# A change to a kernel

A Trainium2 kernel in raw Bass for eight cores. Each change is traced through the code before it is run; then its result is given, and at the end why.

## The reference

~~~python
import math
import jax, jax.numpy as jnp
from jax import lax
import numpy as np
D_MODEL = 1024
BATCH = 8
SEQ = 4096
DEPTH = 2
N_MIXERS = 2
CHUNK = 128
D_FF = 2816
A_WIDTH = 2 * D_MODEL
A_GROUPS = 8
A_GROUP_DIM = A_WIDTH // A_GROUPS
B_HEADS = 4
B_QK_DIM = D_MODEL // B_HEADS
B_V_DIM = 2 * B_QK_DIM
B_V_WIDTH = B_HEADS * B_V_DIM
ROPE_BASE = 10000.0
ALPHA = float((2 * DEPTH) ** 0.25)
BETA = float((8 * DEPTH) ** -0.25)
N_A = (DEPTH + 1) // 2
N_B = DEPTH // 2
LN_EPS = 1e-5
GN_EPS = 1e-6
kernel_name = "deepnorm_macaron_gmlp_retention_hybrid"
def layer_norm(x, g, b):
    xf = x.astype(jnp.float32)
    mu = jnp.mean(xf, axis=-1, keepdims=True)
    var = jnp.mean(jnp.square(xf - mu), axis=-1, keepdims=True)
    y = (xf - mu) * lax.rsqrt(var + LN_EPS)
    return (y * g.astype(jnp.float32) + b.astype(jnp.float32)).astype(x.dtype)
def swiglu(x, w_gate, w_up, w_down):
    return (jax.nn.silu(x @ w_gate) * (x @ w_up)) @ w_down
def chunked_spatial_gating(x, w_in, ln_g, ln_b, w_s, b_s, w_out):
    B, S, _ = x.shape
    nc = S // CHUNK
    z = jax.nn.gelu(x @ w_in, approximate=False)
    u, v = jnp.split(z, 2, axis=-1)
    v = layer_norm(v, ln_g, ln_b)
    v = v.reshape(B, nc, CHUNK, A_GROUPS, A_GROUP_DIM)
    causal = jnp.tril(jnp.ones((CHUNK, CHUNK), dtype=bool))
    w = jnp.where(causal[None], w_s, jnp.zeros((), w_s.dtype)).astype(v.dtype)
    mixed = jnp.einsum('gts,bcsgd->bctgd', w, v)
    mixed = mixed + b_s.T.astype(v.dtype)[None, None, :, :, None]
    gated = u * mixed.reshape(B, S, A_WIDTH)
    return gated @ w_out
def rotary(x, pos):
    half = x.shape[-1] // 2
    inv = ROPE_BASE ** (-jnp.arange(half, dtype=jnp.float32) / half)
    ang = pos.astype(jnp.float32)[:, None] * inv[None, :]
    cos = jnp.cos(ang)[None, :, None, :].astype(x.dtype)
    sin = jnp.sin(ang)[None, :, None, :].astype(x.dtype)
    x1, x2 = x[..., :half], x[..., half:]
    return jnp.concatenate([x1 * cos - x2 * sin, x1 * sin + x2 * cos], axis=-1)
def retention(x, w_in, w_out):
    B, S, _ = x.shape
    nc = S // CHUNK
    proj = x @ w_in
    q, k, v, g = jnp.split(proj, [D_MODEL, 2 * D_MODEL, 2 * D_MODEL + B_V_WIDTH], axis=-1)
    pos = jnp.arange(S)
    q = rotary(q.reshape(B, S, B_HEADS, B_QK_DIM), pos).astype(jnp.float32)
    k = (rotary(k.reshape(B, S, B_HEADS, B_QK_DIM), pos).astype(jnp.float32)
         * (B_QK_DIM ** -0.5))
    v = v.reshape(B, S, B_HEADS, B_V_DIM).astype(jnp.float32)
    log_gamma = jnp.log1p(-jnp.exp2(-5.0 - jnp.arange(B_HEADS, dtype=jnp.float32)))
    idx = jnp.arange(CHUNK, dtype=jnp.float32)
    rel = idx[:, None] - idx[None, :]
    intra_decay = jnp.where(rel >= 0,
                            jnp.exp(log_gamma[:, None, None] * jnp.maximum(rel, 0.0)),
                            0.0)
    query_decay = jnp.exp(log_gamma[:, None] * (idx + 1.0))[None, :, :, None]
    key_decay = jnp.exp(log_gamma[:, None] * (CHUNK - 1.0 - idx))[None, :, :, None]
    chunk_decay = jnp.exp(log_gamma * CHUNK)[None, :, None, None]
    def to_chunks(t):
        return t.reshape(B, nc, CHUNK, B_HEADS, t.shape[-1]).transpose(1, 0, 3, 2, 4)
    def step(state, inp):
        qi, ki, vi = inp
        scores = jnp.einsum('bhtd,bhsd->bhts', qi, ki) * intra_decay[None]
        inner = jnp.einsum('bhts,bhsv->bhtv', scores, vi)
        cross = jnp.einsum('bhtd,bhdv->bhtv', qi, state) * query_decay
        new_state = state * chunk_decay + jnp.einsum('bhsd,bhsv->bhdv', ki * key_decay, vi)
        return new_state, inner + cross
    state0 = jnp.zeros((B, B_HEADS, B_QK_DIM, B_V_DIM), jnp.float32)
    _, y = lax.scan(step, state0, (to_chunks(q), to_chunks(k), to_chunks(v)))
    y = y.transpose(1, 0, 3, 2, 4).reshape(B, S, B_HEADS, B_V_DIM)
    mu = jnp.mean(y, axis=-1, keepdims=True)
    var = jnp.mean(jnp.square(y - mu), axis=-1, keepdims=True)
    y = ((y - mu) * lax.rsqrt(var + GN_EPS)).reshape(B, S, B_V_WIDTH).astype(x.dtype)
    return (jax.nn.silu(g) * y) @ w_out
def setup_inputs(seed: int = 0) -> dict:
    key = jax.random.key(seed)
    ks = jax.random.split(key, 16)
    f32 = jnp.float32
    nrm = lambda k, shape, scale: jax.random.normal(k, shape, f32) * scale
    x = jax.random.normal(ks[0], (BATCH, SEQ, D_MODEL), f32)
    ln_g = 1.0 + nrm(ks[1], (DEPTH, 3, D_MODEL), 0.1)
    ln_b = nrm(ks[2], (DEPTH, 3, D_MODEL), 0.02)
    ffn_w_gate = nrm(ks[3], (DEPTH, 2, D_MODEL, D_FF), D_MODEL ** -0.5)
    ffn_w_up = nrm(ks[4], (DEPTH, 2, D_MODEL, D_FF), D_MODEL ** -0.5)
    ffn_w_down = nrm(ks[5], (DEPTH, 2, D_FF, D_MODEL), BETA * D_FF ** -0.5)
    a_w_in = nrm(ks[6], (N_A, D_MODEL, 2 * A_WIDTH), D_MODEL ** -0.5)
    a_ln_g = 1.0 + nrm(ks[7], (N_A, A_WIDTH), 0.1)
    a_ln_b = nrm(ks[8], (N_A, A_WIDTH), 0.02)
    a_w_s = nrm(ks[9], (N_A, A_GROUPS, CHUNK, CHUNK), CHUNK ** -0.5)
    a_b_s = 1.0 + nrm(ks[10], (N_A, A_GROUPS, CHUNK), 0.1)
    a_w_out = nrm(ks[11], (N_A, A_WIDTH, D_MODEL), BETA * A_WIDTH ** -0.5)
    b_w_in = nrm(ks[12], (N_B, D_MODEL, 2 * D_MODEL + 2 * B_V_WIDTH), D_MODEL ** -0.5)
    b_w_out = nrm(ks[13], (N_B, B_V_WIDTH, D_MODEL), BETA * B_V_WIDTH ** -0.5)
    return {"x": x, "ln_g": ln_g, "ln_b": ln_b,
            "ffn_w_gate": ffn_w_gate, "ffn_w_up": ffn_w_up, "ffn_w_down": ffn_w_down,
            "a_w_in": a_w_in, "a_ln_g": a_ln_g, "a_ln_b": a_ln_b,
            "a_w_s": a_w_s, "a_b_s": a_b_s, "a_w_out": a_w_out,
            "b_w_in": b_w_in, "b_w_out": b_w_out}
def reference(x, ln_g, ln_b, ffn_w_gate, ffn_w_up, ffn_w_down,
              a_w_in, a_ln_g, a_ln_b, a_w_s, a_b_s, a_w_out,
              b_w_in, b_w_out):
    for i in range(DEPTH):
        f = swiglu(x, ffn_w_gate[i, 0], ffn_w_up[i, 0], ffn_w_down[i, 0])
        x = layer_norm(ALPHA * x + 0.5 * f, ln_g[i, 0], ln_b[i, 0])
        j = i // N_MIXERS
        if i % N_MIXERS == 0:
            h = chunked_spatial_gating(x, a_w_in[j], a_ln_g[j], a_ln_b[j],
                                       a_w_s[j], a_b_s[j], a_w_out[j])
        else:
            h = retention(x, b_w_in[j], b_w_out[j])
        x = layer_norm(ALPHA * x + h, ln_g[i, 1], ln_b[i, 1])
        f = swiglu(x, ffn_w_gate[i, 1], ffn_w_up[i, 1], ffn_w_down[i, 1])
        x = layer_norm(ALPHA * x + 0.5 * f, ln_g[i, 2], ln_b[i, 2])
    return x
~~~

## The kernel

This version passes the check below. Parts that the changes do not touch are left out, as marked.

~~~python
import math
from collections import deque
from contextlib import ExitStack
import numpy as np
import concourse.bass as bass
import concourse.mybir as mybir
from concourse.bass_utils import run_bass_kernel_spmd
F32 = mybir.dt.float32
BF16 = mybir.dt.bfloat16
I32 = mybir.dt.int32
AF = mybir.ActivationFunctionType
ALU = mybir.AluOpType
AX = mybir.AxisListType
D = 1024
SEQ = 4096
NB = 8
DFF = 2816
KD = D // 128
KF = DFF // 128
DEPTH = 2
ALPHA = float((2 * DEPTH) ** 0.25)
LN_EPS = 1e-5
GN_EPS = 1e-6
CELL = 256
SLOT_BYTES = 8192
NSLOT = 8
NLOW = 6
NXB = 9
T = 1024
NT = SEQ // T
NC = T // 128
NG = T // 512
GAMMAS = [1.0 - 2.0 ** (-5.0 - h) for h in range(4)]
LOG_GAMMAS = [math.log1p(-(2.0 ** (-5.0 - h))) for h in range(4)]
class Tl:
    def __init__(self, ap, space, c0, c1):
        self.ap = ap
        self.space = space
        self.c0 = c0
        self.c1 = c1
    def cells(self):
        return [(self.space, c) for c in range(self.c0, self.c1)]
class Many:
    def __init__(self, ap, parts):
        self.ap = ap
        self.parts = parts
        self.space = parts[0].space
    def cells(self):
        return [c for p in self.parts for c in p.cells()]
class Eng:
    def __init__(self, prog, name, is_pe=False):
        self.prog = prog
        self.name = name
        self.is_pe = is_pe
        self.q = []
        self.sem = prog.new_sem(name)
        self.cnt = 0
        self.known = {}
class Prog:
    def __init__(self, nc, stack):
# ... lines 61 to 73 left out
        self.arena = stack.enter_context(nc.sbuf_tensor("arena", [128, self.arena_bytes // 4], F32))
        self.sp_off = 0
        self.psum = stack.enter_context(nc.psum_tensor("ps", [128, 8, 512], F32))
    def new_sem(self, name):
        h = self.stack.enter_context(self.nc.semaphore("s%d_%s" % (len(self.sems), name)))
        self.sems.append(h)
        return len(self.sems) - 1
    def alloc(self, nbytes):
        nbytes = (nbytes + CELL - 1) // CELL * CELL
        off = self.sp_off
        self.sp_off += nbytes
        self.hwm = max(getattr(self, "hwm", 0), self.sp_off)
        assert self.sp_off <= self.arena_bytes, "arena overflow %d" % self.sp_off
        return off
    def view(self, off, nelem, dt):
        esz = 4 if dt in (F32, I32) else 2
        nb = nelem * esz
        assert off % 4 == 0 and nb % 4 == 0
        ap = self.arena[:, off // 4:(off + nb) // 4]
        if dt != F32:
            ap = ap.bitcast(dt)
        return Tl(ap, "sb", off // CELL, (off + nb + CELL - 1) // CELL)
    def tile(self, nelem, dt):
        esz = 4 if dt in (F32, I32) else 2
        return self.view(self.alloc(nelem * esz), nelem, dt)
    def sub(self, tl, lo, hi, dt):
        esz = 4 if dt in (F32, I32) else 2
        base = tl.c0 * CELL
        return Tl(tl.ap[:, lo:hi], "sb", (base + lo * esz) // CELL, (base + hi * esz + CELL - 1) // CELL)
    def bank(self, b, lo=0, hi=512):
        return Tl(self.psum[:, b, lo:hi], "ps", b, b + 1)
    def op(self, eng, fn, reads=(), writes=(), signal=True, dma_sem=None):
        deps = {}
        cells = self.cells
        ps_reads = [t for t in reads if t.space == "ps"]
        if ps_reads:
            reads = [t for t in reads if t.space != "ps"]
            writes = list(writes) + ps_reads
        for t in reads:
            for c in t.cells():
                st = cells.get(c)
                if st is not None and st[0] is not None:
                    s, v = st[0]
                    if deps.get(s, 0) < v:
                        deps[s] = v
        for t in writes:
            for c in t.cells():
                st = cells.get(c)
                if st is not None:
                    if st[0] is not None:
                        s, v = st[0]
                        if deps.get(s, 0) < v:
                            deps[s] = v
                    for s, v in st[1].items():
                        if deps.get(s, 0) < v:
                            deps[s] = v
        waits = []
        for s, v in deps.items():
            if eng.is_pe and s in self.pe_sems:
                continue
            if eng.known.get(s, 0) >= v:
                continue
            eng.known[s] = v
            waits.append((s, v))
        if dma_sem is not None:
            self.dma_cnt[dma_sem] = self.dma_cnt.get(dma_sem, 0) + 16
            evt = (dma_sem, self.dma_cnt[dma_sem])
            inc = (dma_sem, 16)
        else:
            evt = (eng.sem, eng.cnt + 1)
            if signal:
                eng.cnt += 1
                inc = (eng.sem, 1)
            else:
                inc = None
        for t in reads:
            for c in t.cells():
                st = cells.get(c)
                if st is None:
                    st = cells[c] = [None, {}]
                if st[1].get(evt[0], 0) < evt[1]:
                    st[1][evt[0]] = evt[1]
        for t in writes:
            for c in t.cells():
                cells[c] = [evt, {}]
        eng.q.append((waits, fn, inc))
        return evt
    def emit(self):
        nc = self.nc
        sems = self.sems
        def run(q):
            def body(e):
                for waits, fn, inc in q:
                    for s, v in waits:
                        e.wait_ge(sems[s], v)
                    ins = fn(e)
                    if inc is not None:
                        ins.then_inc(sems[inc[0]], inc[1])
            return body
# ... lines 173 to 178 left out
class Ring:
    def __init__(self, kern):
        P = kern.P
        self.P = P
        self.slots = kern.slots
        self.sems = [[P.new_sem("slot%d_%d" % (i, j)) for j in range(2)] for i in range(NSLOT)]
        self.free = deque(range(NSLOT))
        self.queue = deque()
        self.live = {}
        self.low_only = False
    def add(self, key, parts, low):
        self.queue.append((key, parts, low))
    def pump(self):
        P = self.P
        while self.queue:
            key, parts, low = self.queue[0]
            s = None
            for cand in self.free:
                if cand < NLOW or not (low or self.low_only):
                    s = cand
                    break
            if s is None:
                return
            self.free.remove(s)
            self.queue.popleft()
            lo = 0
            tls = []
            for j, (src, a, b) in enumerate(parts):
                part = P.sub(self.slots[s], lo, lo + a * b, BF16)
                lo += a * b
                v = part.ap.rearrange("p (a b) -> p a b", b=b)
                tl = Tl(v, "sb", part.c0, part.c1)
                P.op(P.pool, lambda e, v=v, src=src: e.dma_start(out=v, in_=src), writes=[tl], dma_sem=self.sems[s][j])
                tls.append(tl)
            self.live[key] = (s, tls)
    def get(self, key):
        return self.live[key][1]
    def slot_of(self, key):
        return self.live[key][0]
    def release(self, key):
        s, _ = self.live.pop(key)
        self.free.append(s)
        self.pump()
class Kern:
# ... lines 223 to 229 left out
        self.wg = dt("ffn_w_gate", [2, 2, D, DFF], F32, kind="ExternalInput").ap()
# ... lines 231 to 243 left out
    def mm(self, out, lhsT, rhs, start, stop, reads, signal=None, loose=False):
        P = self.P
        if signal is None:
            signal = stop
        o, l, r = out.ap, lhsT, rhs
        kw = {"skip_group_check": True} if loose else {}
        P.op(P.pe, lambda e: e.matmul(o, l, r, start=start, stop=stop, **kw), reads=reads, writes=[out], signal=signal)
    def act_fn(self, out, in_, func, bias=None, scale=None, extra_reads=(), accum=None):
        P = self.P
        kw = {}
        if bias is not None:
            kw["bias"] = bias
        if scale is not None:
            kw["scale"] = scale
        wr = [out]
        if accum is not None:
            kw["accum_out"] = accum.ap
            wr.append(accum)
        o, i = out.ap, in_.ap
        P.op(P.act, lambda e: e.activation(o, i, func, **kw), reads=[in_] + list(extra_reads), writes=wr)
    def tt(self, out, in0, in1, op):
        P = self.P
        o, a, b = out.ap, in0.ap, in1.ap
        P.op(P.dve, lambda e: e.tensor_tensor(o, a, b, op), reads=[in0, in1], writes=[out])
    def ts(self, out, in0, s1, s2, op0, op1=None, extra_reads=()):
        P = self.P
        o, a = out.ap, in0.ap
        if op1 is None:
            P.op(P.dve, lambda e: e.tensor_scalar(o, a, s1, None, op0), reads=[in0] + list(extra_reads), writes=[out])
        else:
            P.op(P.dve, lambda e: e.tensor_scalar(o, a, s1, s2, op0, op1), reads=[in0] + list(extra_reads), writes=[out])
    def stt(self, out, in0, scalar, in1, op0, op1, extra_reads=()):
        P = self.P
        o, a, b = out.ap, in0.ap, in1.ap
        P.op(P.dve, lambda e: e.scalar_tensor_tensor(o, a, scalar, b, op0, op1),
             reads=[in0, in1] + list(extra_reads), writes=[out])
    def dma(self, out, in_, sem, xpose=False):
        P = self.P
        o, i = out.ap, in_.ap
        if xpose:
            P.op(P.sp, lambda e: e.dma_start_transpose(out=o, in_=i), reads=[in_], writes=[out], dma_sem=sem)
        else:
            P.op(P.sp, lambda e: e.dma_start(out=o, in_=i), reads=[in_], writes=[out], dma_sem=sem)
    def dram(self, ap, name, c0=0, c1=1):
        return Tl(ap, "dr_" + name, c0, c1)
    def pair(self, b):
        return Tl(self.P.psum[:, b:b + 2, :], "ps", b, b + 2)
    def with_ap(self, tl, ap):
        return Many(ap, [tl])
    def small(self):
        s = self.smalls[self.small_i % len(self.smalls)]
        self.small_i += 1
        return s
    def rsqrt(self, sm, col, n):
        P = self.P
        def f(i):
            return P.sub(sm, col + i * n, col + (i + 1) * n, F32)
        def fi(i):
            t = f(i)
            return Tl(t.ap.bitcast(I32), "sb", t.c0, t.c1)
        x, y, t, w, r = f(0), f(1), f(2), f(3), f(4)
        k0, k1 = 0.703952253, 2.38924456
        k2 = 3.0 / (k0 * k0)
        k3 = 0.5 * k0 * k0 * k0
        self.ts(fi(1), fi(0), 1, None, ALU.logical_shift_right)
        self.ts(fi(1), fi(1), -1.0, float(0x5F1FFFF9), ALU.mult, ALU.add)
        for (a, b, c) in ((y, w, k1), (w, r, k2)):
            if n == 1:
                self.stt(t, a, a.ap, x, ALU.mult, ALU.mult)
            else:
                self.tt(t, a, a, ALU.mult)
                self.tt(t, t, x, ALU.mult)
            self.stt(b, t, -c, a, ALU.add, ALU.mult)
        self.ts(r, r, k3, None, ALU.mult)
        return r
# ... lines 319 to 341 left out
    def alloc_all(self):
        P = self.P
        self.xbuf = [P.tile(D, F32) for _ in range(NXB)]
        self.xT_all = P.tile(KD * T, BF16)
        self.xT_cell = self.xT_all.c0
        self.Gt = P.tile(D, F32)
        self.Bt = P.tile(D, F32)
        self.xb = [P.tile(D, BF16) for _ in range(2)]
        self.xb_i = 0
        self.a_wsT = P.tile(1024, BF16)
        self.a_bias = P.tile(2048, F32)
        self.a_gcol = P.tile(16, F32)
        self.a_bcol = P.tile(16, F32)
        self.S_off = P.alloc(16384)
        self.S = [P.view(self.S_off + h * 4096, 1024, F32) for h in range(4)]
        self.mask = P.tile(128, F32)
        self.ident = P.tile(128, F32)
        self.ones_f = P.tile(128, F32)
        self.ident16 = P.tile(128, BF16)
        self.vdec = P.tile(16, F32)
        self.epsB = P.tile(16, F32)
        self.inv = P.tile(1, F32)
        self.smalls = [P.tile(64, F32) for _ in range(6)]
# ... lines 365 to 378 left out
        self.gt_i = 0
    def xT(self, k, t0, t1):
        c = self.xT_cell + k * (T * 2 // CELL)
        return Tl(self.xT_all.ap[:, k * T + t0:k * T + t1], "sb", c + t0 * 2 // CELL, c + (t1 * 2 + CELL - 1) // CELL)
    def ws_tiles(self, specs):
        off = self.ws
        out = []
        for n, dt in specs:
            out.append(self.P.view(off, n, dt))
            off += n * (4 if dt == F32 else 2)
            off = (off + CELL - 1) // CELL * CELL
        assert off <= self.ws_end, (off, self.ws_end)
        return out
    def plan_loads(self):
        R = self.ring
# ... lines 394 to 409 left out
        for ti in range(self.ntiles):
# ... lines 411 to 427 left out
    def head(self):
        P = self.P
# ... lines 430 to 452 left out
        self.act_fn(self.inv, self.inv, AF.Exp, scale=-math.log(10000.0) / 128.0)
# ... lines 454 to 464 left out
    def load_x(self, ti, c):
        b = (ti * NC + c) % NXB
        r0 = ti * T + c * 128
        self.dma(self.xbuf[b], self.dram(self.x[r0:r0 + 128, :], "x"), self.xld_sems[b])
    def cast_x(self, c, src):
        xb = self.xb[self.xb_i % 2]
        self.xb_i += 1
        self.act_fn(xb, src, AF.Copy)
        self.xpose_x(c, xb)
    def load_gb(self, si):
        li, part = si // 3, si % 3
        for (dst, src, s) in ((self.Gt, self.ln_g, 0), (self.Bt, self.ln_b, 1)):
            ap = dst.ap.rearrange("p (o f) -> p o f", o=1)
            self.dma(self.with_ap(dst, ap), self.dram(src[li, part:part + 1, :].partition_broadcast(128), "lnp"),
                     self.gb_sems[s])
    def flush_pending(self, n=NC):
        pend, self.pending = self.pending[:n], self.pending[n:]
        for f in pend:
            f()
    def bg_step(self, n=1):
        for _ in range(n):
            if self.bg_ops:
                self.bg_ops.pop(0)()
    def dma_consts(self):
        P = self.P
        wst, bs = self.S[0], self.S[2]
        d3 = wst.ap.rearrange("p (g s) -> p g s", s=128)
        self.dma(self.with_ap(wst, d3), self.dram(self.a_w_s[0].rearrange("g t s -> t g s"), "ws"), P.new_sem("ac"))
        bsrc = self.a_b_s[0:1].rearrange("o g t -> o (g t)").partition_broadcast(128)
        self.dma(self.with_ap(bs, bs.ap.rearrange("p (o f) -> p o f", o=1)), self.dram(bsrc, "bs"), P.new_sem("ac"))
        for dst, src in ((self.a_gcol, self.a_ln_g), (self.a_bcol, self.a_ln_b)):
            d_ap = dst.ap
            s_ap = src[0].rearrange("(c p) -> p c", p=128)
            P.op(P.sp, lambda e, d_ap=d_ap, s_ap=s_ap: e.dma_start(out=d_ap, in_=s_ap, allow_slow_non_contiguous=True),
                 writes=[dst], dma_sem=P.new_sem("ac"))
    def setup_a(self):
        P = self.P
# ... lines 502 to 527 left out
    def rot_bg(self):
        PI = math.pi
        TWO_PI = 2.0 * math.pi
        C1 = 6.28125
        C2 = TWO_PI - C1
        MAGIC = 12582912.0
        a0, a1, a2, pos0 = self.S
        ops = self.bg_ops
        for ti in range(self.ntiles):
# ... lines 537 to 539 left out
            ops.append(lambda: self.ts(a1, a1, -MAGIC, None, ALU.add))
            ops.append(lambda: self.stt(a0, a1, -C1, a0, ALU.mult, ALU.add))
            ops.append(lambda: self.stt(a0, a1, -C2, a0, ALU.mult, ALU.add))
            ops.append(lambda: self.ts(a1, a0, PI, TWO_PI, ALU.is_gt, ALU.mult))
            ops.append(lambda: self.tt(a0, a0, a1, ALU.subtract))
            ops.append(lambda: self.ts(a1, a0, -PI, TWO_PI, ALU.is_lt, ALU.mult))
            ops.append(lambda: self.tt(a0, a0, a1, ALU.add))
            ops.append(lambda: self.ts(a2, a0, PI / 2.0, None, ALU.add))
            ops.append(lambda: self.ts(a1, a2, PI, TWO_PI, ALU.is_gt, ALU.mult))
            ops.append(lambda: self.tt(a2, a2, a1, ALU.subtract))
            def fin(ti=ti):
                self.act_fn(a0, a0, AF.Sin)
                self.act_fn(a2, a2, AF.Sin)
                self.dma(self.dram(self.rot[ti, 0], "rot", 2 * ti, 2 * ti + 1), a2, self.rot_sems[0])
                self.dma(self.dram(self.rot[ti, 1], "rot", 2 * ti + 1, 2 * ti + 2), a0, self.rot_sems[1])
            ops.append(fin)
    def ln_chunk(self, ti, si, c, yb, coef, eps):
        P = self.P
        z = self.xt[c]
        last = si == 5
        z3 = self.with_ap(z, z.ap.rearrange("p (b f) -> p b f", f=512))
        self.stt(z3, z3, coef, yb, ALU.mult, ALU.add)
        def rest():
            sm = self.small()
            for hf in range(2):
                o, i = sm.ap[:, hf * 6:hf * 6 + 6], z.ap[:, hf * 512:(hf + 1) * 512]
                P.op(P.dve, lambda e, o=o, i=i: e.bn_stats(o, i), reads=[z], writes=[sm])
            mv, st = sm.ap[:, 12:14], sm.ap[:, 0:12]
            P.op(P.dve, lambda e: e.bn_aggr(mv, st), reads=[sm], writes=[sm])
            x = P.sub(sm, 16, 17, F32)
            self.ts(x, P.sub(sm, 13, 14, F32), eps, None, ALU.add)
            r = self.rsqrt(sm, 16, 1)
            self.stt(z, z, sm.ap[:, 12:13], self.Gt, ALU.subtract, ALU.mult, extra_reads=[sm])
            self.stt(z, z, r.ap, self.Bt, ALU.mult, ALU.add, extra_reads=[r])
        def fin():
            if last:
                b = (ti * NC + c) % NXB
                r0 = ti * T + c * 128
                self.dma(self.dram(self.out[r0:r0 + 128, :], "out", ti * NC + c, ti * NC + c + 1), z, self.xst_sems[b])
                return
            self.cast_x(c, z)
            if si == 3:
                b = (ti * NC + c) % NXB
                self.dma(self.dram(self.xs[c * 128:(c + 1) * 128, :], "xs", c, c + 1), z, self.xst_sems[b])
        return rest, fin
    def prefetch_xT(self, ti, bufs):
        P = self.P
        for c in range(NC):
            b = c % len(bufs)
            r0 = ti * T + c * 128
            xb = bufs[b]
            P.op(P.pool, lambda e, o=xb.ap, i=self.x[r0:r0 + 128, :]: e.dma_start(out=o, in_=i), writes=[xb],
                 dma_sem=self.x16_sems[b])
            self.xpose_x(c, xb)
    def xpose_x(self, c, xb):
        parts = [self.xT(k, c * 128, (c + 1) * 128) for k in range(KD)]
        ap = self.xT_all.ap.rearrange("p (k t) -> p k t", t=T)[:, :, c * 128:(c + 1) * 128]
        self.dma(Many(ap, parts), xb, self.xp_sems[c], xpose=True)
    def cast_x_pe(self, c, src, bank):
        P = self.P
        xb = self.xb[self.xb_i % 2]
        self.xb_i += 1
        self.act_fn(xb, src, AF.Copy)
        bk = P.bank(bank)
        pb = bk.ap.bitcast(BF16)
        for k in range(KD):
            o, i_ap, idt = pb[:, k * 128:(k + 1) * 128], xb.ap[:, k * 128:(k + 1) * 128], self.ident16
            P.op(P.pe, lambda e, o=o, i_ap=i_ap: e.transpose(o, i_ap, idt.ap), reads=[xb, idt], writes=[bk],
                 signal=(k == KD - 1))
        parts = [self.xT(k, c * 128, (c + 1) * 128) for k in range(KD)]
        ap = self.xT_all.ap.rearrange("p (k t) -> p k t", t=T)[:, :, c * 128:(c + 1) * 128]
        src3 = Many(pb.rearrange("p (k t) -> p k t", t=128), [bk])
        dst = Many(ap, parts)
        P.op(P.dve, lambda e, o=dst.ap, i=src3.ap: e.tensor_copy(o, i), reads=[src3], writes=[dst])
    def down(self, ti, si, keys, nf, lhs, coef, eps, merge, c_list=tuple(range(NC)), pairs=(4, 6)):
        R = self.ring
        tiles = []
        for s, key in enumerate(keys):
            (tl,) = R.get(key)
            for f in range(4 * s, min(4 * s + 4, nf)):
                tiles.append((f, tl, f - 4 * s, key))
        groups = [[c] for c in c_list]
        if merge:
            groups = [[c] for c in c_list[:-2]] + [list(c_list[-2:])]
        for grp in groups:
            order = list(tiles)
            final = c_list[-1] in grp and c_list[-1] == NC - 1
            if len(grp) > 1:
                order.sort(key=lambda t: (R.slot_of(t[3]) >= NLOW, t[0]))
            banks = {c: self.pair(pairs[c % 2] if not (len(grp) > 1 and c == grp[1]) else 0) for c in grp}
            for i, (f, tl, fi, key) in enumerate(order):
                for c in grp:
                    b0 = banks[c].c0
                    for half in range(2):
                        self.mm(self.P.bank(b0 + half), lhs(f, c).ap, tl.ap[:, fi, half * 512:(half + 1) * 512],
                                i == 0, i == len(order) - 1, reads=[tl, lhs(f, c)])
                if final and (i == len(order) - 1 or order[i + 1][3] != key):
                    R.release(key)
            parts = [self.ln_chunk(ti, si, c, banks[c], coef, eps) for c in grp]
            for rest, fin in parts:
                rest()
            for c, (rest, fin) in zip(grp, parts):
                if si == 5:
                    fin()
                    if ti + 1 < self.ntiles:
                        self.load_x(ti + 1, c)
                elif c >= NC - 2:
                    self.pending.append(fin)
                else:
                    fin()
    def ffn(self, ti, li, j, si):
        P = self.P
        R = self.ring
        wst = self.ws_tiles([(T, BF16)] * KF + [(512, F32)] * 2)
        h, sg = wst[:KF], wst[KF:]
# ... lines 655 to 658 left out
        for (i, g) in units:
# ... lines 660 to 667 left out
            for fl in range(nfl):
# ... lines 669 to 676 left out
                self.act_fn(tmp, bg, AF.Silu)
                self.tt(P.sub(h[fc], g * 512, (g + 1) * 512, BF16), tmp, bu, ALU.mult)
                if u == 0 or u == 2:
                    self.flush_pending(1)
                if u == 2 and not (ti == 0 and si == 0):
                    self.load_gb(si)
                if ti == 0 and si == 0 and u == 16:
                    self.setup_a()
                if i >= 2:
                    self.bg_step(2)
                u += 1
            if g == NG - 1:
                for key in keys:
                    R.release(key)
        self.bg_step(1000)
        if si == 5 and ti + 1 < self.ntiles:
            self.prefetch_xT(ti + 1, self.xb + [P.view(t.c0 * CELL, D, BF16) for t in sg])
        self.down(ti, si, [base + ("d", s) for s in range(6)], KF,
                  lambda f, c: P.sub(h[f], c * 128, (c + 1) * 128, BF16), 2.0 * ALPHA, 4.0 * LN_EPS, merge=(si == 0))
    def mixer_a(self, ti, si):
        P = self.P
        R = self.ring
        R.low_only = True
        tl = self.ws_tiles([(2048, BF16)] * NC + [(2048, F32)] * 3 + [(512, F32)] * 4)
        vln, vt, ut, mt = tl[:NC], tl[NC:NC + 3], tl[NC + 3:NC + 5], tl[NC + 5:NC + 7]
        vt.append(P.view(ut[0].c0 * CELL, 2048, F32))
        wv = [R.get((ti, "av", i))[0] for i in range(4)]
        bi = 2
        vsm = {}
        def v_part(c, vg):
            nonlocal bi
            if vg == 0:
                vsm[c] = self.small()
            vtb = vt[c % 4 if c < 7 else 0]
            bk = P.bank(bi % 4)
            bi += 1
# ... lines 713 to 745 left out
        for ug in range(4):
            (wu,) = R.get((ti, "au", ug))
            for g in range(NG):
                for fl in range(4):
# ... lines 750 to 758 left out
                    for c in range(4):
                        self.mm(P.bank(bm.c0, c * 128, (c + 1) * 128), cells[c].ap,
                                self.a_wsT.ap[:, G8 * 128:(G8 + 1) * 128], True, True, reads=[cells[c], self.a_wsT],
                                signal=(c == 3))
                    u_t, m_t = ut[i % 2], mt[i % 2]
                    i += 1
                    self.act_fn(u_t, bu, AF.Gelu)
                    v3 = "p (c t) -> p c t"
                    bias = P.sub(self.a_bias, fc * 128, (fc + 1) * 128, F32)
                    bias4 = self.with_ap(bias, bias.ap.unsqueeze(1).broadcast_to([128, 4, 128]))
                    self.stt(self.with_ap(m_t, m_t.ap.rearrange(v3, t=128)), Many(bm.ap.rearrange(v3, t=128), [bm]),
                             self.a_gcol.ap[:, fc:fc + 1], bias4, ALU.mult, ALU.add, extra_reads=[self.a_gcol])
                    off0 = (vln[g * 4].c0 - vln[0].c0) * (CELL // 2)
                    allv = self.vln_ap(vln)
                    o_ap = allv[:, off0:off0 + 4 * 2048].rearrange("p (c f) -> p c f", f=2048)[:, :, fc * 128:(fc + 1) * 128]
                    self.tt(Many(o_ap, cells), self.with_ap(m_t, m_t.ap.rearrange(v3, t=128)),
                            self.with_ap(u_t, u_t.ap.rearrange(v3, t=128)), ALU.mult)
            R.release((ti, "au", ug))
        self.down(ti, si, [(ti, "ao", s) for s in range(4)], 16,
                  lambda f, c: P.sub(vln[c], f * 128, (f + 1) * 128, BF16), ALPHA, LN_EPS, merge=False)
        R.low_only = False
        R.pump()
    def vln_ap(self, vln):
        off = vln[0].c0 * CELL
        return self.P.view(off, NC * 2048, BF16).ap
    def mixer_b(self, ti, si):
        P = self.P
        R = self.ring
        R.low_only = True
        xo = [b.c0 * CELL for b in self.xt]
        cosT, sinT = P.view(xo[0], T, F32), P.view(xo[1], T, F32)
        qT = [P.view(xo[2 + 2 * p], 1024, BF16) for p in range(2)]
        kT = [P.view(xo[2 + 2 * p] + 2048, 1024, BF16) for p in range(2)]
        vv = [[P.view(xo[3 + 2 * p] + 1024 * c, 512, BF16) for c in range(4)] for p in range(2)]
        kt = [[P.view(xo[6] + 2048 * p + 1024 * hf, 512, BF16) for hf in range(2)] for p in range(2)]
        sct = [P.view(xo[7] + 1024 * p, 512, BF16) for p in range(2)]
        tl = self.ws_tiles([(T, BF16)] * 16 + [(1024, BF16)] * 2 + [(512, F32)] * 12 + [(512, BF16)] * 4)
        gT, Sbf, ta, tb, sg, ys, gk = tl[:16], tl[16:18], tl[18], tl[19], tl[20:25], tl[25:30], tl[30:34]
        gT_all = P.view(gT[0].c0 * CELL, 16 * T, BF16).ap.rearrange("p (f t) -> p f t", t=T)
        self.dma(cosT, self.dram(self.rot[ti, 0], "rot", 2 * ti, 2 * ti + 1), self.rot_sems[0])
        self.dma(sinT, self.dram(self.rot[ti, 1], "rot", 2 * ti + 1, 2 * ti + 2), self.rot_sems[1])
        if ti == 0:
            for h in range(4):
                P.op(P.dve, lambda e, s=self.S[h]: e.memset(s.ap, 0.0), writes=[self.S[h]])
        cnt = {"b": 0, "s": 0, "sg": 0, "ys": 0}
        sgs, yss, stats = {}, {}, {}
        g512 = [GAMMAS[h] ** 512 for h in range(4)]
        def bank():
            cnt["b"] += 1
            return P.bank((cnt["b"] - 1) % 4)
        def state0(u):
            h = u // 2
            self.act_fn(Sbf[cnt["s"] % 2], self.S[h], AF.Copy, scale=float(g512[h]))
        def proj(u):
            h, g, p = u // 2, u % 2, u % 2
            wq, wk = R.get((ti, "bqk", h))
            sl = slice(g * 512, (g + 1) * 512)
            cs, sn = P.sub(cosT, g * 512, (g + 1) * 512, F32), P.sub(sinT, g * 512, (g + 1) * 512, F32)
            for (w, dst) in ((wq, qT[p]), (wk, kT[p])):
                bb = []
                for hf in range(2):
                    bk = bank()
                    for k in range(KD):
                        xk = self.xT(k, g * 512, (g + 1) * 512)
                        self.mm(bk, w.ap[:, k, hf * 128:(hf + 1) * 128], xk.ap, k == 0, k == KD - 1, reads=[w, xk])
                    bb.append(bk)
                    if hf == 0:
                        yield
                d0, d1 = P.sub(dst, 0, 512, BF16), P.sub(dst, 512, 1024, BF16)
                self.tt(ta, bb[0], cs, ALU.mult)
                self.tt(tb, bb[1], sn, ALU.mult)
                self.tt(d0, ta, tb, ALU.subtract)
                self.tt(ta, bb[0], sn, ALU.mult)
                self.tt(tb, bb[1], cs, ALU.mult)
                self.tt(d1, ta, tb, ALU.add)
                if w is wk:
                    if g == 1:
                        R.release((ti, "bqk", h))
                    for hf in range(2):
                        o = kt[p][hf]
                        self.dma(self.with_ap(o, o.ap.rearrange("p (c d) -> p c d", d=128)), (d0, d1)[hf],
                                 self.kt_sems[2 * p + hf], xpose=True)
                yield
            (wv,) = R.get((ti, "bv", h))
            for c in range(4):
                bk = bank()
                for k in range(KD):
                    xk = self.xT(k, g * 512 + c * 128, g * 512 + (c + 1) * 128)
                    self.mm(bk, xk.ap, wv.ap[:, k, :], k == 0, k == KD - 1, reads=[wv, xk])
                self.act_fn(vv[p][c], bk, AF.Identity, scale=self.vdec.ap[:, h * 4 + c:h * 4 + c + 1], extra_reads=[self.vdec])
                if c == 3 and g == 1:
                    R.release((ti, "bv", h))
                yield
            bk = bank()
            for c in range(4):
                for hf in range(2):
                    a = slice(hf * 512 + c * 128, hf * 512 + (c + 1) * 128)
                    self.mm(P.bank(bk.c0, c * 128, (c + 1) * 128), kT[p].ap[:, a], qT[p].ap[:, a], hf == 0, hf == 1,
                            reads=[kT[p], qT[p]], signal=(c == 3 and hf == 1))
            v3 = "p (c t) -> p c t"
            self.tt(self.with_ap(sct[p], sct[p].ap.rearrange(v3, t=128)), Many(bk.ap.rearrange(v3, t=128), [bk]),
                    Many(self.mask.ap.unsqueeze(1).broadcast_to([128, 4, 128]), [self.mask]), ALU.mult)
            yield
        def group_norm(u):
            h, g = u // 2, u % 2
            sm = stats[u]
            def col(i):
                return P.sub(sm, i * 4, i * 4 + 4, F32)
            nm, e2, sq, x = col(0), col(1), col(2), col(4)
            self.ts(nm, nm, -1.0 / 512, None, ALU.mult)
            self.tt(sq, nm, nm, ALU.mult)
            self.tt(x, e2, self.with_ap(self.epsB, self.epsB.ap[:, h * 4:(h + 1) * 4]), ALU.add)
            self.tt(x, x, sq, ALU.subtract)
            r = self.rsqrt(sm, 16, 4)
            for c in range(4):
                y = yss[(u, c)]
                self.stt(y, y, nm.ap[:, c:c + 1], sgs[(u, c)], ALU.add, ALU.mult, extra_reads=[sm])
                self.act_fn(gk[c], y, AF.Identity, scale=r.ap[:, c:c + 1], extra_reads=[r])
                t0 = g * 512 + c * 128
                parts = [P.sub(gT[h * 4 + j], t0, t0 + 128, BF16) for j in range(4)]
                self.dma(Many(gT_all[:, h * 4:(h + 1) * 4, t0:t0 + 128], parts), gk[c],
                         self.gt_sems[self.gt_i % 8], xpose=True)
                self.gt_i += 1
        def loop(u, steps):
            h, g, p = u // 2, u % 2, u % 2
            (wg,) = R.get((ti, "bg", h))
            S = self.S[h]
            sm = stats[u] = self.small()
            for c in range(4):
                bk = bank()
                for k in range(KD):
                    xk = self.xT(k, g * 512 + c * 128, g * 512 + (c + 1) * 128)
                    self.mm(bk, xk.ap, wg.ap[:, k, :], k == 0, k == KD - 1, reads=[wg, xk])
                s_t = sgs[(u, c)] = sg[cnt["sg"] % 5]
                cnt["sg"] += 1
                self.act_fn(s_t, bk, AF.Silu)
                if c == 3 and g == 1:
                    R.release((ti, "bg", h))
                by = P.bank(4 + c % 2)
                cc = slice(c * 128, (c + 1) * 128)
                sb = Sbf[cnt["s"] % 2]
                self.mm(by, sct[p].ap[:, cc], vv[p][c].ap, True, False, reads=[sct[p], vv[p][c]])
                for hf in range(2):
                    self.mm(by, qT[p].ap[:, hf * 512 + c * 128:hf * 512 + (c + 1) * 128],
                            sb.ap[:, hf * 512:(hf + 1) * 512], False, hf == 1, reads=[qT[p], sb])
                for hf in range(2):
                    ko = kt[p][hf]
                    self.mm(P.bank(6 + hf), ko.ap[:, cc], vv[p][c].ap, c == 0, c == 3, reads=[ko, vv[p][c]], signal=True,
                            loose=True)
                cnt["s"] += 1
                pS = self.pair(6)
                S3 = self.with_ap(S, S.ap.rearrange("p (b f) -> p b f", f=512))
                if c < 3:
                    nb = Sbf[cnt["s"] % 2]
                    self.stt(self.with_ap(nb, nb.ap.rearrange("p (b f) -> p b f", f=512)), S3, float(g512[h]), pS,
                             ALU.mult, ALU.add)
                else:
                    self.stt(S3, S3, float(g512[h]), pS, ALU.mult, ALU.add)
                y = yss[(u, c)] = ys[cnt["ys"] % 5]
                cnt["ys"] += 1
                self.act_fn(y, by, AF.Copy, accum=P.sub(sm, c, c + 1, F32))
                self.act_fn(gk[c], by, AF.Square, scale=float(512.0 ** -0.5), accum=P.sub(sm, 4 + c, 5 + c, F32))
                if c == 3 and u < 7:
                    state0(u + 1)
                if c == 3 and u == 7:
                    group_norm(u)
                steps[c]()
            if u < 7:
                group_norm(u)
        def advance(gen, n):
            for _ in range(n):
                next(gen, None)
        def reload(c):
            b = (ti * NC + c) % NXB
            self.dma(self.xt[c], self.dram(self.xs[c * 128:(c + 1) * 128, :], "xs", c, c + 1), self.xld_sems[b])
        def outp(cl, pairs):
            self.down(ti, si, [(ti, "bo", s) for s in range(4)], 16,
                      lambda f, c: P.sub(gT[f], c * 128, (c + 1) * 128, BF16), ALPHA, LN_EPS, merge=False,
                      c_list=cl, pairs=pairs)
        g0 = proj(0)
        advance(g0, 2)
        self.flush_pending()
        self.load_gb(si)
        advance(g0, 100)
        state0(0)
        for u in range(7):
            gen = proj(u + 1)
            loop(u, [lambda n=n, gen=gen: advance(gen, n) for n in (2, 2, 2, 3)])
        for c in range(4):
            reload(c)
        loop(7, [lambda: None] + [lambda c=c: outp((c,), (0, 2)) for c in range(3)])
        for c in range(4, NC):
            reload(c)
        outp((3,), (0, 2))
        outp(tuple(range(4, NC)), (4, 6))
        R.low_only = False
        R.pump()
_CACHE = {}
def kernel(**inputs):
    x = np.ascontiguousarray(inputs["x"], dtype=np.float32)
    if "nc" not in _CACHE:
        k = Kern()
        _CACHE["nc"] = k.build()
# ... lines 962 to 973 left out
~~~

## The check

Each version is built for the chip and then run in the instruction-level simulator with its race detector on. The run must end, and the outputs must be finite and agree with the reference within bounds. A version can fail by a data race, a semaphore race, a deadlock, NaN or inf, wrong values, a read of memory that it has not written, or a refusal by the build. The simulator fills memory that was never written with NaN and refuses most reads of bytes that still belong to an earlier tile.

## Change 1, to the kernel above

~~~diff
--- before.py
+++ after.py
@@ -272,11 +272,16 @@
             P.op(P.dve, lambda e: e.tensor_scalar(o, a, s1, None, op0), reads=[in0] + list(extra_reads), writes=[out])
         else:
             P.op(P.dve, lambda e: e.tensor_scalar(o, a, s1, s2, op0, op1), reads=[in0] + list(extra_reads), writes=[out])
-    def stt(self, out, in0, scalar, in1, op0, op1, extra_reads=()):
+    def stt(self, out, in0, scalar, in1, op0, op1, extra_reads=(), accum=None):
         P = self.P
         o, a, b = out.ap, in0.ap, in1.ap
-        P.op(P.dve, lambda e: e.scalar_tensor_tensor(o, a, scalar, b, op0, op1),
-             reads=[in0, in1] + list(extra_reads), writes=[out])
+        kw = {}
+        wr = [out]
+        if accum is not None:
+            kw["accum_out"] = accum.ap
+            wr.append(accum)
+        P.op(P.dve, lambda e: e.scalar_tensor_tensor(o, a, scalar, b, op0, op1, **kw),
+             reads=[in0, in1] + list(extra_reads), writes=wr)
     def dma(self, out, in_, sem, xpose=False):
         P = self.P
         o, i = out.ap, in_.ap
@@ -553,23 +558,20 @@
                 self.dma(self.dram(self.rot[ti, 0], "rot", 2 * ti, 2 * ti + 1), a2, self.rot_sems[0])
                 self.dma(self.dram(self.rot[ti, 1], "rot", 2 * ti + 1, 2 * ti + 2), a0, self.rot_sems[1])
             ops.append(fin)
-    def ln_chunk(self, ti, si, c, yb, coef, eps):
-        P = self.P
+    def ln_chunk(self, ti, si, c, yb, coef, eps, junk):
         z = self.xt[c]
         last = si == 5
+        sm = self.small()
+        P = self.P
+        nm, sq, x = P.sub(sm, 0, 1, F32), P.sub(sm, 1, 2, F32), P.sub(sm, 16, 17, F32)
         z3 = self.with_ap(z, z.ap.rearrange("p (b f) -> p b f", f=512))
-        self.stt(z3, z3, coef, yb, ALU.mult, ALU.add)
+        self.stt(z3, z3, coef, yb, ALU.mult, ALU.add, accum=nm)
+        self.ts(nm, nm, -1.0 / D, None, ALU.mult)
+        self.act_fn(junk, z, AF.Square, bias=nm.ap, extra_reads=[nm], accum=sq)
         def rest():
-            sm = self.small()
-            for hf in range(2):
-                o, i = sm.ap[:, hf * 6:hf * 6 + 6], z.ap[:, hf * 512:(hf + 1) * 512]
-                P.op(P.dve, lambda e, o=o, i=i: e.bn_stats(o, i), reads=[z], writes=[sm])
-            mv, st = sm.ap[:, 12:14], sm.ap[:, 0:12]
-            P.op(P.dve, lambda e: e.bn_aggr(mv, st), reads=[sm], writes=[sm])
-            x = P.sub(sm, 16, 17, F32)
-            self.ts(x, P.sub(sm, 13, 14, F32), eps, None, ALU.add)
+            self.ts(x, sq, 1.0 / D, eps, ALU.mult, ALU.add)
             r = self.rsqrt(sm, 16, 1)
-            self.stt(z, z, sm.ap[:, 12:13], self.Gt, ALU.subtract, ALU.mult, extra_reads=[sm])
+            self.stt(z, z, nm.ap, self.Gt, ALU.add, ALU.mult, extra_reads=[nm])
             self.stt(z, z, r.ap, self.Bt, ALU.mult, ALU.add, extra_reads=[r])
         def fin():
             if last:
@@ -611,7 +613,7 @@
         src3 = Many(pb.rearrange("p (k t) -> p k t", t=128), [bk])
         dst = Many(ap, parts)
         P.op(P.dve, lambda e, o=dst.ap, i=src3.ap: e.tensor_copy(o, i), reads=[src3], writes=[dst])
-    def down(self, ti, si, keys, nf, lhs, coef, eps, merge, c_list=tuple(range(NC)), pairs=(4, 6)):
+    def down(self, ti, si, keys, nf, lhs, coef, eps, merge, junk, c_list=tuple(range(NC)), pairs=(4, 6), hold=None):
         R = self.ring
         tiles = []
         for s, key in enumerate(keys):
@@ -635,7 +637,10 @@
                                 i == 0, i == len(order) - 1, reads=[tl, lhs(f, c)])
                 if final and (i == len(order) - 1 or order[i + 1][3] != key):
                     R.release(key)
-            parts = [self.ln_chunk(ti, si, c, banks[c], coef, eps) for c in grp]
+            parts = [self.ln_chunk(ti, si, c, banks[c], coef, eps, junk) for c in grp]
+            if hold is not None:
+                hold.extend(parts)
+                continue
             for rest, fin in parts:
                 rest()
             for c, (rest, fin) in zip(grp, parts):
@@ -690,9 +695,10 @@
                     R.release(key)
         self.bg_step(1000)
         if si == 5 and ti + 1 < self.ntiles:
-            self.prefetch_xT(ti + 1, self.xb + [P.view(t.c0 * CELL, D, BF16) for t in sg])
+            self.prefetch_xT(ti + 1, self.xb[:1] + [P.view(t.c0 * CELL, D, BF16) for t in sg])
         self.down(ti, si, [base + ("d", s) for s in range(6)], KF,
-                  lambda f, c: P.sub(h[f], c * 128, (c + 1) * 128, BF16), 2.0 * ALPHA, 4.0 * LN_EPS, merge=(si == 0))
+                  lambda f, c: P.sub(h[f], c * 128, (c + 1) * 128, BF16), 2.0 * ALPHA, 4.0 * LN_EPS, merge=(si == 0),
+                  junk=self.xb[1] if si == 5 else P.view(sg[0].c0 * CELL, D, BF16))
     def mixer_a(self, ti, si):
         P = self.P
         R = self.ring
@@ -775,7 +781,8 @@
                             self.with_ap(u_t, u_t.ap.rearrange(v3, t=128)), ALU.mult)
             R.release((ti, "au", ug))
         self.down(ti, si, [(ti, "ao", s) for s in range(4)], 16,
-                  lambda f, c: P.sub(vln[c], f * 128, (f + 1) * 128, BF16), ALPHA, LN_EPS, merge=False)
+                  lambda f, c: P.sub(vln[c], f * 128, (f + 1) * 128, BF16), ALPHA, LN_EPS, merge=False,
+                  junk=P.view(ut[0].c0 * CELL, D, BF16))
         R.low_only = False
         R.pump()
     def vln_ap(self, vln):
@@ -809,12 +816,36 @@
         def state0(u):
             h = u // 2
             self.act_fn(Sbf[cnt["s"] % 2], self.S[h], AF.Copy, scale=float(g512[h]))
+        def proj_v(u, c):
+            h, g, p = u // 2, u % 2, u % 2
+            (wv,) = R.get((ti, "bv", h))
+            bk = bank()
+            for k in range(KD):
+                xk = self.xT(k, g * 512 + c * 128, g * 512 + (c + 1) * 128)
+                self.mm(bk, xk.ap, wv.ap[:, k, :], k == 0, k == KD - 1, reads=[wv, xk])
+            self.act_fn(vv[p][c], bk, AF.Identity, scale=self.vdec.ap[:, h * 4 + c:h * 4 + c + 1], extra_reads=[self.vdec])
+            if c == 3 and g == 1:
+                R.release((ti, "bv", h))
+        def gate(u, c):
+            h, g = u // 2, u % 2
+            (wg,) = R.get((ti, "bg", h))
+            bk = bank()
+            for k in range(KD):
+                xk = self.xT(k, g * 512 + c * 128, g * 512 + (c + 1) * 128)
+                self.mm(bk, xk.ap, wg.ap[:, k, :], k == 0, k == KD - 1, reads=[wg, xk])
+            s_t = sgs[(u, c)] = sg[cnt["sg"] % 5]
+            cnt["sg"] += 1
+            self.act_fn(s_t, bk, AF.Silu)
+            if c == 3 and g == 1:
+                R.release((ti, "bg", h))
         def proj(u):
             h, g, p = u // 2, u % 2, u % 2
             wq, wk = R.get((ti, "bqk", h))
-            sl = slice(g * 512, (g + 1) * 512)
+            if u == 0:
+                for c in range(4):
+                    proj_v(u, c)
             cs, sn = P.sub(cosT, g * 512, (g + 1) * 512, F32), P.sub(sinT, g * 512, (g + 1) * 512, F32)
-            for (w, dst) in ((wq, qT[p]), (wk, kT[p])):
+            for (w, dst) in (((wk, kT[p]), (wq, qT[p])) if u == 0 else ((wq, qT[p]), (wk, kT[p]))):
                 bb = []
                 for hf in range(2):
                     bk = bank()
@@ -839,16 +870,13 @@
                         self.dma(self.with_ap(o, o.ap.rearrange("p (c d) -> p c d", d=128)), (d0, d1)[hf],
                                  self.kt_sems[2 * p + hf], xpose=True)
                 yield
-            (wv,) = R.get((ti, "bv", h))
-            for c in range(4):
-                bk = bank()
-                for k in range(KD):
-                    xk = self.xT(k, g * 512 + c * 128, g * 512 + (c + 1) * 128)
-                    self.mm(bk, xk.ap, wv.ap[:, k, :], k == 0, k == KD - 1, reads=[wv, xk])
-                self.act_fn(vv[p][c], bk, AF.Identity, scale=self.vdec.ap[:, h * 4 + c:h * 4 + c + 1], extra_reads=[self.vdec])
-                if c == 3 and g == 1:
-                    R.release((ti, "bv", h))
-                yield
+            if u > 0:
+                for c in range(4):
+                    proj_v(u, c)
+                    yield
+            else:
+                for c in range(4):
+                    gate(u, c)
             bk = bank()
             for c in range(4):
                 for hf in range(2):
@@ -871,6 +899,8 @@
             self.tt(x, x, sq, ALU.subtract)
             r = self.rsqrt(sm, 16, 4)
             for c in range(4):
+                if c == 1 or c == 3:
+                    yield
                 y = yss[(u, c)]
                 self.stt(y, y, nm.ap[:, c:c + 1], sgs[(u, c)], ALU.add, ALU.mult, extra_reads=[sm])
                 self.act_fn(gk[c], y, AF.Identity, scale=r.ap[:, c:c + 1], extra_reads=[r])
@@ -881,19 +911,11 @@
                 self.gt_i += 1
         def loop(u, steps):
             h, g, p = u // 2, u % 2, u % 2
-            (wg,) = R.get((ti, "bg", h))
             S = self.S[h]
             sm = stats[u] = self.small()
             for c in range(4):
-                bk = bank()
-                for k in range(KD):
-                    xk = self.xT(k, g * 512 + c * 128, g * 512 + (c + 1) * 128)
-                    self.mm(bk, xk.ap, wg.ap[:, k, :], k == 0, k == KD - 1, reads=[wg, xk])
-                s_t = sgs[(u, c)] = sg[cnt["sg"] % 5]
-                cnt["sg"] += 1
-                self.act_fn(s_t, bk, AF.Silu)
-                if c == 3 and g == 1:
-                    R.release((ti, "bg", h))
+                if u > 0:
+                    gate(u, c)
                 by = P.bank(4 + c % 2)
                 cc = slice(c * 128, (c + 1) * 128)
                 sb = Sbf[cnt["s"] % 2]
@@ -920,36 +942,47 @@
                 self.act_fn(gk[c], by, AF.Square, scale=float(512.0 ** -0.5), accum=P.sub(sm, 4 + c, 5 + c, F32))
                 if c == 3 and u < 7:
                     state0(u + 1)
-                if c == 3 and u == 7:
-                    group_norm(u)
+                if u == 7 and c < 3:
+                    next(norm6, None)
                 steps[c]()
-            if u < 7:
-                group_norm(u)
+            if u < 6:
+                for _ in group_norm(u):
+                    pass
         def advance(gen, n):
             for _ in range(n):
                 next(gen, None)
         def reload(c):
             b = (ti * NC + c) % NXB
             self.dma(self.xt[c], self.dram(self.xs[c * 128:(c + 1) * 128, :], "xs", c, c + 1), self.xld_sems[b])
-        def outp(cl, pairs):
+        def outp(cl, pairs, hold=None):
             self.down(ti, si, [(ti, "bo", s) for s in range(4)], 16,
                       lambda f, c: P.sub(gT[f], c * 128, (c + 1) * 128, BF16), ALPHA, LN_EPS, merge=False,
-                      c_list=cl, pairs=pairs)
+                      junk=P.view(ta.c0 * CELL, D, BF16), c_list=cl, pairs=pairs, hold=hold)
         g0 = proj(0)
-        advance(g0, 2)
+        state0(0)
+        advance(g0, 1)
         self.flush_pending()
         self.load_gb(si)
         advance(g0, 100)
-        state0(0)
         for u in range(7):
             gen = proj(u + 1)
             loop(u, [lambda n=n, gen=gen: advance(gen, n) for n in (2, 2, 2, 3)])
         for c in range(4):
             reload(c)
-        loop(7, [lambda: None] + [lambda c=c: outp((c,), (0, 2)) for c in range(3)])
+        norm6 = group_norm(6)
+        loop(7, [lambda: None] * 4)
         for c in range(4, NC):
             reload(c)
-        outp((3,), (0, 2))
+        hold = []
+        for c in range(2):
+            outp((c,), (0, 2), hold)
+        for _ in group_norm(7):
+            pass
+        for c in range(2, 4):
+            outp((c,), (0, 2), hold)
+        for rest, fin in hold:
+            rest()
+            fin()
         outp(tuple(range(4, NC)), (4, 6))
         R.low_only = False
         R.pump()
~~~

### Trace

1. Inventory, in diff order.
- `stt` gains `accum`, adding a write tile and `accum_out`.
- `ln_chunk` takes its `small()` before `rest`. It sums z through `stt` into column 0 and squares on ACT into column 1, with output to `junk`. The bn_stats/bn_aggr pair goes.
- `down` gains `junk` and `hold`; with `hold` it stores the parts and continues.
- `ffn` prefetches through 3 buffers instead of 4. Junk is `xb[1]` at si 5, otherwise the bytes of `sg[0]`.
- `mixer_a` uses the bytes of `ut[0]` as junk.
- `mixer_b` gains `proj_v` and `gate`. Unit 0 runs v, then k, then q, then four gates. `group_norm` becomes a generator. Norm 6 moves into loop 7, norm 7 moves between output projections, and `state0(0)` moves up.

2. The new `stt` form. The operands are z3 [128,2,512] fp32 in SBUF, yb from a PSUM pair, and an fp32 [128,1] SBUF destination. Only one tensor input is in PSUM, which the Trainium skill's PSUM page allows for VectorE. Its scalar-operands page describes accumulator reads and refuses int32 ones; this one is fp32. Whether the builder accepts a three-dimensional output with one accumulator column is not in the printed lines. The instruction's accumulator is per partition, so the intended value is the sum over 1024 elements. Some uncertainty about the builder remains here.

3. Does `nm` reach its readers in order? nm, sq and x are columns 0, 1 and 16 of one 256-byte small, so all lie in one cell. `wr.append(accum)` registers the DVE write. `self.ts(nm, nm, ...)` then finds the DVE's own semaphore in `deps` and waits, since only PE skips its own. The Square lists `extra_reads=[nm]`, so ACT waits. It writes sq in the same cell, and `ts(x, sq, ...)` waits on ACT. The first `stt` of `rest` writes z, which ACT has read, and `st[1]` records that dependency. Every link is a cell dependency.

4. Arithmetic. nm becomes -sum/1024. Square(z + nm) sums to 1024·var. x = sq/1024 + eps, the same quantity as before. `rsqrt` uses columns 16 to 20, which do not touch 0 or 1. The `stt` with `self.Gt` uses `ALU.add` with the negated mean, so the sign agrees. Junk is bf16, but the accumulator destination is fp32, as with the passing `gk[c]` Square. The values agree.

5. Do the junk buffers overwrite anything live? In ffn, `sg[0]` is 512 fp32 = 2048 bytes, and 1024 bf16 is 2048 bytes; the last `tmp` use precedes `down`. At si 5 the prefetch writes into both sg tiles, and junk is `xb[1]`, which `self.xb[:1]` leaves out. At si 5 `fin` makes no cast, so xb is not needed there. In mixer_a, ut[0] has been consumed by the last `tt`. In mixer_b, `ta` is last used by proj(7), which ends within loop(6). Nothing live is hit.

6. Prefetch with three buffers: c = 0..7 gives b = 0,1,2,0,1,2,0,1. The load for c=3 writes xb[0] and must wait for transpose 0, which itself waited for load 0 on `x16_sems[0]`. So two increments of one semaphore are never in flight together. The prefetch's waits point only to earlier operations, so here Pool and SP form no cycle.

7. Unit 0. `g0 = proj(0)` is lazy; `state0(0)` reads S[0] after the ti=0 memset, or the earlier tile's final write, and fills Sbf[0]. `advance(g0, 1)` runs proj_v(0,0..3), which writes vv[0] in xo[3], then the k matmuls for hf=0, and yields. Does anything clobber xt[6] or xt[7] before the pending fins for chunks 6 and 7 read them? kt lies in xo[6] and sct in xo[7]. Both are written only after `flush_pending`, because the kt transpose follows hf=1. xt[3]'s own fin was issued inside the preceding `down`. Tokens 0 to 511 of xT come from chunks 0 to 3, which were not pending. The question closes at the yield under `if hf == 0`.

8. Are the weights resident for the early gate? plan_loads is left out. In the old code `R.get((ti,"bg",0))` came at the start of loop(0), and nothing was released between the start of proj(0) and there, because its releases need g == 1. No pump could have added bg there, so it was already live at proj(0). Its DMA completion is a cell dependency on wg.

9. Yield counts. proj(u>0) yields 2+2+4+1 = 9, and the steps advance 2+2+2+3 = 9. proj(0) is drained by 100. By loop(7), all of proj(7) is issued, so reloading xt[0..3] is ordered behind its tracked readers of cosT, sinT and the parity 0 tiles.

10. The delayed norm 6 is tested against the five-deep rings. Unit 6 takes counts 24 to 27, slots 4,0,1,2, in both sg and ys. Loop 7, c=0: gate and y take slot 3, then `next` handles chunk 0 (slot 4) and stops at the c==1 yield. c=1: slot 4 is reused after that; `next` handles chunks 1 and 2 (slots 0,1). c=2: slot 0 is reused, and `next` handles chunk 3 (slot 2). c=3: slot 1 is reused. Each reuse follows the last issued read. For unit 0 the four early gates take slots 0 to 3 and gate(1,0) takes slot 4, after which norm 0 has already run. No value is lost.

11. gk in loop 7. Square writes gk[c] as scrap, and norm 6 may write gk[c] afterwards and transpose it. For example, gk[0]: Square(7,0), norm 6 chunk 0, DMA. gk[3]: norm 6 chunk 3 at c=2, DMA, then Square(7,3), which waits on the DMA's read of the cell. Eight gt_sems cycle in the same order, and each gk rewrite waits for its previous DMA, so reuse of a semaphore is ordered.

12. Smalls, ring of six. With stats[6]=n and stats[7]=n+1, held chunks 0 to 3 take n+2 to n+5. norm 7 runs after chunk 1, and stats[7] is still intact. Chunk 4 takes n+6, the slot of stats[6], which norm 6 has finished with. The merged pair at si 0 needs only two. The ring is exactly sufficient.

13. outp(0) and outp(1) read gT at tokens 0 to 255, which belong to g=0. Unit 6 is the last such writer, and norm 6 is exhausted at c=2. Chunks 2 and 3 are also g=0. Chunks 4 to 7 need norm 7, which is issued before them. PSUM pairs 0 and 2 alternate, and each is evacuated by the immediate `stt`, not by `rest`, so holding does not keep banks open. Reloading xt[4..7] before norm 7 is harmless, since that norm reads only ys, sg, gk, the small and `epsB`.

14. Held fins cast chunks 0 to 3 into xT after all gates have been issued; the transposes wait on the PE readers. `hold` skips only the si 5 and c ≥ 6 branches, and neither applies to chunks 0 to 3. Release of the bo slots still happens in the last `down`, whose list ends at 7.

15. Weighing. No fault was found in ordering, ring lifetimes or values. The riskiest new access is norm 6's late read of sg/ys and its small; it closes with `next(norm6, None)` coming before each reuse in loop 7. The remaining doubt is the builder's treatment of `accum_out` on the three-dimensional `scalar_tensor_tensor`. The forecast is that the check is passed.

Verdict before the run: it passes the check (chance of passing: 82 in 100).

### Result

The version passed the check. It also gave the right result on a Trainium2 chip.

## Why change 1 passed

A near version gave wrong values:

~~~text
output 0 (8, 4096, 1024): relative error 1.004e-01 (under 2e-2 is asked for); farthest at (1, 1, 728): -2.3389217853546143 for 3.910064697265625
~~~

From that version to this one:

~~~diff
--- before.py
+++ after.py
@@ -899,7 +899,6 @@
             self.tt(x, x, sq, ALU.subtract)
             r = self.rsqrt(sm, 16, 4)
-            yield
             for c in range(4):
-                if c == 2:
+                if c == 1 or c == 3:
                     yield
                 y = yss[(u, c)]
~~~

The most breakable place is the delayed norm of unit 6, which shares five-deep `sg` and `ys` rings with loop 7. By the code's counters, unit 6 holds slots 4, 0, 1, 2, and unit 7 writes slots 3, 4, 0, 1. So (6,0) must be consumed before `gate(u, c)` and the `by` copy of c=1 refill slot 4. The line `if c == 1 or c == 3:` ensures this: the first `next(norm6, None)` consumes chunk 0, the second chunks 1 and 2, the third chunk 3.

The near version had a bare `yield` after `rsqrt`, so its first call did only the statistics. At c=1, slot 4 was overwritten in both rings. The second call then read unit 7's gate and y as (6,0). Its in-place `self.stt(y, y, ...)` also altered (7,1)'s y before norm 7. Dependencies are tracked by cell, so the accesses were ordered and the data were finite but wrong.

The message's farthest point, sequence position 1, lies in chunk 0 of the first tile, where (6,0) feeds `gT`. The message gives no slot or pair, so the tie is likely rather than shown, but the differing lines alter only when norm 6's chunks are issued. The rule comes from the code.

The trace in hindsight. The forecast was right. Step 10 decided it: its slot table (unit 6 in 4, 0, 1, 2; slot 4 reused only after chunk 0) is the one the near version violates. One step is false: step 12, "The ring is exactly sufficient". At most four smalls are live in this stretch: stats[7] with two held chunks makes three, and after norm 7 the four held chunks make four, out of six. The conclusion that none is overwritten stands. Step 8 leans on `plan_loads`, left out, but argues from the old order of gets and releases. The pass settles the doubt of steps 2 and 15 about `accum_out` on the three-dimensional `scalar_tensor_tensor`, in the builder and on the chip.

To carry over. When a consumer of ring buffers becomes a generator run inside a later producer's loop, tabulate for each `next` which chunks it really consumes and check that each slot is read before the iteration that refills it. Cell-based waits order these accesses but do not preserve the older value.
